# A change to a kernel

A Trainium2 kernel in raw Bass. Each change is traced through the code before it is run; then its result is given, and at the end why.

## The inputs

From the reference program:

~~~python
D_MODEL = 1024
BATCH = 1
SEQ = 1024
DEPTH = 1
DEC_BATCH = 8
DEC_SEQ = 1
PAST_LEN = 8192
PAGE_SIZE = 128
MIX_WIDTH = D_MODEL
SB_WIDTH = MIX_WIDTH // 2
SSM_WIDTH = MIX_WIDTH - SB_WIDTH
SB_HEAD_DIM = 64
SB_HEADS = SB_WIDTH // SB_HEAD_DIM
SB_BIAS_INIT = -8.0
SSM_GROUP = 16
SSM_GROUPS = SSM_WIDTH // SSM_GROUP
SSM_STATE = 64
D_FF = 2816
N_MEM = 256
X_HEADS = 4
X_HEAD_DIM = D_MODEL // X_HEADS
Q_BLOCK = 128
EPS = 1e-6
DT_MIN = 0.001
DT_MAX = 0.1
A_RE_CLIP = -1e-4
kernel_name = 'hymba_stickbreak_s5_macaron_step'
F32 = jnp.float32
~~~

The reference program's inputs, by name, type and shape:

~~~text
x_prompt: float32 [1, 1024, 1024]
x_sample: float32 [8, 1, 1024]
cache_k: float32 [1, 640, 128, 8, 64]
cache_v: float32 [1, 640, 128, 8, 64]
state_ssm_re: float32 [1, 8, 32, 64]
state_ssm_im: float32 [1, 8, 32, 64]
cache_mem_k: float32 [1, 8, 256, 4, 256]
cache_mem_v: float32 [1, 8, 256, 4, 256]
page_table: int32 [8, 64]
mem_prompt: float32 [1, 256, 1024]
g_ffn1: float32 [1, 1024]
w_ffn1_gate: float32 [1, 1024, 2816]
w_ffn1_up: float32 [1, 1024, 2816]
w_ffn1_down: float32 [1, 2816, 1024]
g_mix: float32 [1, 1024]
w_in: float32 [1, 1024, 2048]
sb_bias: float32 [1, 8]
ssm_a_re: float32 [1, 32, 64]
ssm_a_im: float32 [1, 32, 64]
ssm_log_dt: float32 [1, 32]
ssm_b_re: float32 [1, 32, 64, 16]
ssm_b_im: float32 [1, 32, 64, 16]
ssm_c_re: float32 [1, 32, 16, 64]
ssm_c_im: float32 [1, 32, 16, 64]
ssm_d: float32 [1, 512]
w_glu: float32 [1, 512, 512]
b_glu: float32 [1, 512]
g_sb_out: float32 [1, 512]
g_ssm_out: float32 [1, 512]
w_out: float32 [1, 1024, 1024]
g_xattn: float32 [1, 1024]
g_mem: float32 [1, 1024]
w_xq: float32 [1, 1024, 1024]
w_xk: float32 [1, 1024, 1024]
w_xv: float32 [1, 1024, 1024]
w_xo: float32 [1, 1024, 1024]
g_ffn2: float32 [1, 1024]
w_ffn2_gate: float32 [1, 1024, 2816]
w_ffn2_up: float32 [1, 1024, 2816]
w_ffn2_down: float32 [1, 2816, 1024]
g_final: float32 [1024]
~~~

## The kernel

This version passes the check below. Parts that the changes do not touch are left out, as marked.

~~~python
import math
from contextlib import ExitStack
import concourse.bass as bass
from concourse import mybir
from concourse.alu_op_type import AluOpType as ALU
F32 = mybir.dt.float32
F32R = mybir.dt.float32r
I32 = mybir.dt.int32
ACT = mybir.ActivationFunctionType
AX = mybir.AxisListType
ds = bass.ds
P = 128
# ... lines 13 to 16 left out
NT = NP + NS
# ... lines 18 to 26 left out
class Stream:
    def __init__(self, k, name, width=D, more=()):
# ... lines 29 to 31 left out
        self.begun = name in k.landed_ahead
        self.name, self.split_ahead, self.first = name, k.SPLIT_AHEAD.get(name, 0), k.FIRST_SLOT.get(name, 0)
        self.landed = list(k.landed_ahead[name]) if self.begun else []
# ... lines 35 to 39 left out
    def credits_dve(self, dve):
        dve.sem_inc(self.lo_done, self.ring)
    def load(self, eng, n, c, src, shape=None):
        if self.begun and isinstance(n, int) and n < RAW_RING:
# ... lines 44 to 54 left out
    def hi(self, act, n, c, turn, free=None, used=None):
# ... lines 56 to 61 left out
        if free is not None:
            act.wait_ge(free, used)
        act.activation(self.k.whi[(c + self.first) % W_RING][:, 0:self.width], self.slots[s][:, 0:self.width], ACT.Copy).then_inc(self.hi_done, 1)
    def lo(self, dve, n, c):
        dve.wait_ge(self.hi_done, n + 1)
        if isinstance(n, int) and n < self.split_ahead:
            dve.wait_ge(self.k.lo_ahead[self.name], n + 1)
            dve.sem_inc(self.lo_done, 1)
            return
        s = (c + self.first) % W_RING
        dve.tensor_tensor(self.k.wlo[s][:, 0:self.width], self.slots[self.slot(n, c)][:, 0:self.width],
                          self.k.whi[s][:, 0:self.width].bitcast(F32), ALU.subtract).then_inc(self.lo_done, 1)
# ... lines 74 to 90 left out
class Late:
    def __init__(self, k, name, tiles, src, gain, hi, lo, square=None, acc=None, root=None, mean=None, banks=(), blocks=KD,
                 first=1):
        self.k, self.tiles, self.src, self.gain, self.blocks, self.first_sums = k, tiles, src, gain, blocks, first
        self.has_root = root is not None
        self.hi_, self.lo_, self.square_, self.acc, self.root, self.mean_, self.banks = hi, lo, square, acc, root, mean, banks
# ... lines 97 to 106 left out
    def lo(self, v, m):
        t, k, t0, n = self.at(m)
        v.wait_ge(self.hi_done, m + 1)
        v.scalar_tensor_tensor(out=self.lo_[:, k, t0:t0 + n], in0=self.src(k, t0, n), scalar=self.gain(k),
                               in1=self.hi_[:, k, t0:t0 + n].bitcast(F32), op0=ALU.mult, op1=ALU.subtract).then_inc(self.lo_done, 1)
# ... lines 112 to 274 left out
class Project:
    def __init__(self, k, name, count, src, hi, lo, tiles, banks, blocks=KD, late=None, more=(), operand=None, prepared=False):
        self.prepared = prepared
        self.k, self.count, self.src, self.hi_, self.lo_, self.late, self.operand = k, count, src, hi, lo, late, operand
# ... lines 279 to 293 left out
    def credits_dve(self, v):
        self.w.credits_dve(v)
# ... lines 296 to 307 left out
            if not isinstance(n, int) or n + 3 < self.count:
                hi(n + 3, (c + 3) % 6, turn + ((c + 3) // 2 - c // 2))
            if beside:
                beside(n)
        if ahead:
            self.act_ahead(act)
        self.units(act, step)
    def weight_at(self, m):
        at = (0, 6, 12) if self.late.count() > 15 else (0, 3, 6)
        return at.index(m) if m in at else None
    def act_ahead(self, act):
        if not self.late or self.prepared:
            for n in range(3):
                self.w.hi(act, n, n, n // 2 + 1)
            return
        for m in range(self.late.count()):
            if (n := self.weight_at(m)) is not None:
                self.w.hi(act, n, n, n // 2 + 1)
            self.late.hi(act, m)
        if self.late.has_root:
            for t in range(len(self.tiles)):
                self.late.squares(act, t)
            for t in range(len(self.tiles)):
                self.late.roots(act, t)
    def dve_ahead(self, v):
        if not self.late or self.prepared:
            for n in range(3):
                self.w.lo(v, n, n)
            return
        self.w.lo(v, 0, 0)
        later = {self.late.count() - 4: 1, self.late.count() - 1: 2}
        for m in range(self.late.count()):
            self.late.lo(v, m)
            if m in later:
                self.w.lo(v, later[m], later[m])
        if self.late.has_root:
            for t in range(len(self.tiles)):
                self.late.adds(v, t)
    def dve(self, v, drain=None, ahead=True, beside=None):
        T = len(self.tiles)
        def step(n, c, turn):
            if drain:
                for t, (t0, size) in enumerate(self.tiles):
                    if self.late and self.late.has_root and not self.prepared and n == 0:
                        self.late.invert(v, t)
                    v.wait_ge(self.summed, n * T + (t + 1 + W_RING * T))
                    drain(n, c, t, t0, size, self.bank(c, t))
            if not isinstance(n, int) or n + 3 < self.count:
                self.w.lo(v, n + 3, (c + 3) % 6)
            if beside:
                beside(n)
        if ahead:
            self.dve_ahead(v)
        self.units(v, step)
    def pe(self, pe, beside=None):
        T = len(self.tiles)
        pe.sem_inc(self.summed, W_RING * T)
        def step(n, c, turn):
            self.w.ready(pe, n)
            for t, (t0, size) in enumerate(self.tiles):
                pe.wait_ge(self.drained, n * T + (t + 1))
                if self.operand and n == 0:
                    self.operand(pe, t)
                for k in range(self.blocks):
                    if self.late and not self.prepared and n == 0:
                        self.late.operand(pe, t, k)
                    i = three_passes(pe, self.k.ps[self.bank(c, t)][:, 0:size],
                                     self.k.whi[(c + self.w.first) % 3][:, k * P:(k + 1) * P],
                                     self.k.wlo[(c + self.w.first) % 3][:, k * P:(k + 1) * P],
                                     self.hi_[:, k, t0:t0 + size], self.lo_[:, k, t0:t0 + size], k == 0,
                                     k == self.blocks - 1)
                i.then_inc(self.summed, 1)
                if self.late and self.late.has_root and not self.prepared and n == self.late.first_sums:
                    self.late.sums(pe, t)
            if beside:
                beside(n)
        self.units(pe, step)
class Timetable:
    PER_GROUP = 12
    TICKS = 132
# ... lines 388 to 394 stand in the diff
    OWN = COLUMNS = VALUES + V_TICKS
    STORE = OWN + 1
    ROOM = (26, 22, 19, 29, 26, 29, 19, 29, 12, 19, 19, 19)
    def chunks(self, t):
        b, at = divmod(t, self.PERIOD)
        if b >= self.SCORED_HERE:
            return range(0)
        room = [self.ROOM[(b * self.PERIOD + x) % self.PER_GROUP] for x in range(self.PERIOD)]
        return range(b * self.CHUNKS + self.CHUNKS * sum(room[:at]) // sum(room),
                     b * self.CHUNKS + self.CHUNKS * sum(room[:at + 1]) // sum(room))
    def sample(self, t, after):
        b, rest = divmod(t - after + 1, self.PERIOD)
        return b - 1 if rest == 0 and 1 <= b <= self.SCORED_HERE else None
    def quads(self, t):
        b, at = divmod(t - self.VALUES - (self.PERIOD - 1), self.PERIOD)
        if not (0 <= b < self.WEIGHED_HERE and at < self.V_TICKS):
            return range(0)
        return range(b * self.QUADS + at * self.QUADS // self.V_TICKS,
                     b * self.QUADS + (at + 1) * self.QUADS // self.V_TICKS)
    def weighed(self, t, after):
        b = self.sample(t, after)
        return None if b is None or b >= self.WEIGHED_HERE else b
    def quads_before(self, t):
        return sum(len(self.quads(x)) for x in range(t))
class Decode:
    PAGES = 64
    KC = 2
    KR = 4
    VR = 8
    def __init__(self, k, name):
        self.k, a = k, k.a
        self.keys = a["cache_k"].rearrange("g p n -> p g n")
        self.values = a["cache_v"].rearrange("g p n -> p g n")
        self.kt = k.at(f"{name}_kt", [P, self.KR, self.KC * 512])
        self.vt = k.at(f"{name}_vt", [P, self.VR, 512])
        self.q = k.at(f"{name}_q", [P, 512])
        self.z = k.at(f"{name}_z", [P, 512])
        self.zb = k.at(f"{name}_zb", [P, 512])
        self.e = k.at(f"{name}_e", [P, 512])
        self.w = k.at(f"{name}_w", [P, 512])
        self.mask = k.at(f"{name}_mask", [P, 512])
        self.own = k.at(f"{name}_own", [P, 512])
        self.later_sb = self.own
        self.tri = k.at(f"{name}_tri", [P, P])
        self.bias = k.at(f"{name}_bias", [P, NS])
        self.pages = k.at(f"{name}_pages", [1, NS * self.PAGES], I32)
        self.tables_in = k.sem(f"{name}_tables_in")
        self.consts = k.sem(f"{name}_consts")
        self.q_in = k.sem(f"{name}_q_in")
        self.k_in = [k.sem(f"{name}_k_in{r}") for r in range(self.KR)]
        self.v_in = [k.sem(f"{name}_v_in{r}") for r in range(self.VR)]
        self.k_times_q = k.sem(f"{name}_k_times_q")
        self.scored = k.sem(f"{name}_scored")
        self.biased = k.sem(f"{name}_biased")
        self.kept = k.sem(f"{name}_kept")
        self.softplus_done = k.sem(f"{name}_softplus")
        self.sums = k.sem(f"{name}_sums")
        self.later = k.sem(f"{name}_later")
        self.within = k.sem(f"{name}_within")
        self.logw = k.sem(f"{name}_logw")
        self.weighted = k.sem(f"{name}_w_done")
        self.v_used = k.sem(f"{name}_v_used")
        self.own_done = k.sem(f"{name}_own_done")
        self.columns_done = k.sem(f"{name}_columns")
        self.stored = k.sem(f"{name}_stored")
    def load_tables(self, sp):
        sp.dma_start(self.pages[:, :], self.k.a["page_table"].rearrange("b g -> (b g)").rearrange("(a n) -> a n", a=1)).then_inc(self.tables_in, 16)
        sp.dma_start(self.bias[:, :], self.k.a["sb_bias"].rearrange("(a n) -> a n", a=1).to_broadcast([P, NS])).then_inc(self.tables_in, 16)
        sp.wait_ge(self.tables_in, 32)
    def load_k(self, sp, n):
        b, c = divmod(n, 32)
        if n >= self.KR:
            sp.wait_ge(self.scored, n - self.KR + 1)
        if c == 0:
            if b:
                sp.wait_ge(self.k_times_q, n)
            sp.dma_start(self.q[:, :], self.k.qs_dram[b:b + 1, :].to_broadcast([P, 512])).then_inc(self.q_in, 16)
        for j in range(self.KC):
            at = b * self.PAGES + c * self.KC + j
            page = sp.value_load(self.pages[0:1, at:at + 1], min_val=0, max_val=639)
# ... lines 475 to 567 left out
    def store(self, act, b):
        act.wait_ge(self.columns_done, b + 1)
        act.activation(self.k.osT[:, :, b:b + 1], self.k.ps[6][:, 0:4].rearrange("p (k a) -> p k a", a=1),
                       ACT.Copy).then_inc(self.stored, 1)
# ... lines 572 to 702 left out
class Values:
# ... lines 704 to 759 left out
    def store(self, act, b):
        act.wait_ge(self.columns_done, b + 1)
        act.activation(self.k.osT[:, :, self.FIRST + b:self.FIRST + b + 1],
                       self.k.ps[self.BANKS[b]][:, 0:4].rearrange("p (k a) -> p k a", a=1), ACT.Copy).then_inc(self.stored, 1)
class Kernel:
# ... lines 765 to 780 left out
    def persistent(self):
# ... lines 782 to 829 left out
        self.rows_out = self.sem("rows_out")
# ... lines 831 to 839 left out
    def samples_ahead(self):
# ... lines 841 to 918 left out
        with nc.Block() as block:
            @block.sync
            def _(sp):
# ... lines 922 to 935 left out
                for b, dst in enumerate((self.qs_dram, o["k_sample"], o["v_sample"], self.us_dram)):
                    sp.wait_ge(q["rows_sb"], b + 1)
                    sp.dma_start(dst, proj[:, b * 512:(b + 1) * 512]).then_inc(self.rows_out, 16)
# ... lines 939 to 1074 left out
            def _(v):
# ... lines 1076 to 1082 left out
                def tsc(out, x, s1, s2, op0, op1=None):
                    step(v.tensor_scalar(out, x, s1, s2, op0, op1) if op1 is not None else v.tensor_scalar(out, x, s1, None, op0))
# ... lines 1085 to 1175 left out
                def turn_more(n):
# ... lines 1177 to 1181 left out
                    if 2 * n < P:
# ... lines 1183 to 1185 left out
                        turn_by[:] = [nxt, turn_by[2], nxt] if cur is turn_by_start else [nxt, turn_by[2], turn_by[1]]
# ... lines 1187 to 1376 left out
                for c in range(8):
                    n = IN0 + c
                    if c == 4:
                        pe.wait_ge(q["p_scaled"], 2 * KD)
                    pe.wait_ge(landed[n % RING], 16 * (n // RING + 1))
                    for k in range(KD):
                        r = 32 * (k % 4)
                        i = mm(ps[BANKS_IN[c // 2]][r:r + 32, c % 2 * CH:(c % 2 + 1) * CH], hT[:, 1, k], wide_view(n)[:, k], start=k < 4, stop=k >= 4)
                    i.then_inc(q["used"], 1)
                    if c % 2 and c > 1:
                        out_rows(c // 2 - 1)
                out_rows(3)
    def ffn1(self):
        nc, a, ps = self.nc, self.a, self.ps
        self.cursor = self.arena
        name, tiles, gate, up, down = "ffn", PROMPT_TILES, a["w_ffn1_gate"], a["w_ffn1_up"], a["w_ffn1_down"]
        T, N, GROUPS, DOWNS, DR = 2, NP, FF // 256, 2 * KD, 2
        plan = Timetable()
        hhi, hlo = self.hhi, self.hlo
        self.cursor += 2 * 4 * KD * N
        ghi = self.at(f"{name}_ghi", [P, 2, N], F32R)
        glo = self.at(f"{name}_glo", [P, 2, N], F32R)
        sg = self.at(f"{name}_silu", [P, T, 512])
        gt = self.at(f"{name}_g", [P, T, 512])
        GATE, UP = (0, 1), (2, 3)
        DOWN = (4, 5, 2, 3, 0, 1, 4, 5, 2, 3, 0, 1, 2, 3, 4, 5)
        last_down = lambda bank: max(m for m in range(DOWNS) if DOWN[m] == bank)
        d = Decode(self, name)
        w = Stream(self, name)
        gate_ps = self.sem(f"{name}_gate_ps")
        up_ps = self.sem(f"{name}_up_ps")
        silu = self.sem(f"{name}_silu")
        g_done = self.sem(f"{name}_g_done")
        g_hi = self.sem(f"{name}_g_hi")
        g_lo = self.sem(f"{name}_g_lo")
        down_ps = self.sem(f"{name}_down_ps")
        drained = self.sem(f"{name}_drained")
        units = [("gate", 0, 0)]
        for i in range(GROUPS):
            units += [("up", i, 0), ("gate", i, 1), ("up", i, 1)]
            if i < GROUPS - 1:
                units += [("gate", i + 1, 0)]
            units += [("down", i, 0), ("down", i, 1)]
        number = {u: n for n, u in enumerate(units)}
        def weight_unit(n):
            kind, i, f = units[n]
            if kind == "down":
                return down.rearrange("(b p) n -> p b n", p=P)[:, i * 2 + f:i * 2 + f + 1, :], 1
            return (gate if kind == "gate" else up).rearrange("(k p) n -> p k n", p=P)[:, :, (i * 2 + f) * P:(i * 2 + f + 1) * P], 8
        def split_in(t):
            i, at = divmod(t, plan.PER_GROUP)
            n = {0: 2, 1: 3, 2: 4, 4: 5, 6: 6, 8: 7}.get(at)
            return [] if n is None or i * 6 + n >= len(units) else [i * 6 + n]
        def freed(n):
            kind, i, f = units[n - 3]
            if kind == "down":
                return down_ps, i * DOWNS + DOWNS + 1
            return (gate_ps if kind == "gate" else up_ps), i * (2 * T) + (f + 1) * T
        ticks = range(plan.TICKS)
        with nc.Block() as block:
            @block.sync
            def _(sp):
                def load(n):
                    if n < len(units):
                        src, parts = weight_unit(n)
                        w.load(sp, n, n % 6, src, parts)
                load(0)
                load(1)
                sp.wait_ge(self.rows_out, 64)
                d.load_tables(sp)
                load(2)
                load(3)
                for n in range(d.KR):
                    d.load_k(sp, n)
                for t in ticks:
                    for n in split_in(t):
                        load(n + RAW_RING)
                    for n in plan.chunks(t):
                        if n + d.KR < plan.SCORED_HERE * plan.CHUNKS:
                            d.load_k(sp, n + d.KR)
# ... lines 1457 to 1465 stand in the diff
                        begun = n + 1
            @block.scalar
            def _(act):
                act.sem_inc(silu, T)
                w.hi(act, 0, 0, 1)
                w.hi(act, 1, 1, 1)
                def hi(n):
                    w.hi(act, n, n % 6, n // 2 + 1, *(freed(n) if n >= 3 else (None, None)))
                def silu_tile(i, f, t):
                    act.wait_ge(gate_ps, i * (2 * T) + (f * T + t + 1))
                    act.wait_ge(g_done, i * (2 * T) + (f * T + t + 1))
                    act.activation(sg[:, t], ps[GATE[t]], ACT.Silu).then_inc(silu, 1)
                def g_hi_tile(i, f, t):
                    act.wait_ge(g_done, i * (2 * T) + (f * T + t + 1 + T))
                    act.wait_ge(down_ps, i * DOWNS + 1)
                    act.activation(ghi[:, f, t * 512:(t + 1) * 512], gt[:, t], ACT.Copy).then_inc(g_hi, 1)
                def beside(t):
                    if (b := plan.sample(t, plan.KEEP)) is not None:
# ... lines 1484 to 1495 stand in the diff
                        g_hi_tile(i, 1, at - 6)
                    for n in split_in(t):
                        hi(n)
                    if at in (3, 4):
                        silu_tile(i, 1, at - 3)
                    elif at in (7, 8) and i + 1 < GROUPS:
                        silu_tile(i + 1, 0, at - 7)
                    beside(t)
                for t in range(plan.TICKS, plan.TICKS + plan.PERIOD):
                    beside(t)
# ... lines 1506 to 1517 stand in the diff
                    v.wait_ge(g_lo, i * (2 * T) + (f * T + t + 1))
                    v.tensor_tensor(gt[:, t], sg[:, t], ps[UP[t]], ALU.mult).then_inc(g_done, 1)
                def g_lo_tile(i, f, t):
                    v.wait_ge(g_hi, i * (2 * T) + (f * T + t + 1))
                    part = slice(t * 512, (t + 1) * 512)
                    v.tensor_tensor(glo[:, f, part], gt[:, t], ghi[:, f, part].bitcast(F32), ALU.subtract).then_inc(g_lo, 1)
                def beside(t):
                    if (b := plan.sample(t, plan.SOFT)) is not None:
                        d.softplus(v, b)
                    if (b := plan.sample(t, plan.LATER)) is not None:
                        d.later_pages(v, b)
                    if (b := plan.sample(t, plan.LOGW)) is not None:
                        d.log_weights(v, b)
                    if (b := plan.weighed(t, plan.OWN)) is not None:
                        d.own_heads(v, b)
                def drain(i, m):
                    tile, k = divmod(m, KD)
                    x = self.xT[:, k, tile * 512:(tile + 1) * 512]
                    v.wait_ge(down_ps, i * DOWNS + (m + 2))
                    v.scalar_tensor_tensor(out=x, in0=ps[DOWN[m]], scalar=0.5, in1=x, op0=ALU.mult,
                                           op1=ALU.add).then_inc(drained, 1)
                for t in ticks:
                    i, at = divmod(t, plan.PER_GROUP)
                    chunks = iter(plan.chunks(t))
                    tiles_down = iter(range(4 * (at - 8), 4 * (at - 7)) if at >= 8 else ())
                    def drain_next():
                        m = next(tiles_down, None)
                        if m is not None:
                            drain(i, m)
                    def score_next():
                        n = next(chunks, None)
                        if n is not None:
                            d.score(v, n)
                            drain_next()
                            d.score_heads(v, n)
                            drain_next()
                    if at in (1, 2):
# ... lines 1555 to 1562 stand in the diff
                        g_lo_tile(i, 0, at - 2)
                    elif at in (6, 7):
                        g_lo_tile(i, 1, at - 6)
                    score_next()
                    score_next()
                    for m in tiles_down:
                        drain(i, m)
                    if (b := plan.sample(t, 0)) is not None:
                        d.add_bias(v, b)
                for t in range(plan.TICKS, plan.TICKS + plan.PERIOD):
                    beside(t)
            @block.tensor
            def _(pe):
                pe.sem_inc(down_ps, 1)
                def unit_tile(kind, i, f, t):
                    is_up = kind == "up"
                    n = number[kind, i, f]
                    if t == 0:
                        w.ready(pe, n)
                    pe.wait_ge(g_done if is_up else silu, i * (2 * T) + (f * T + t + 1))
                    bank = (UP if is_up else GATE)[t]
                    if is_up and f == 0 and i:
                        pe.wait_ge(drained, (i - 1) * DOWNS + last_down(bank) + 1)
                    elif not is_up and f == 1 and i:
                        pe.wait_ge(drained, (i - 1) * DOWNS + last_down(bank) + 1)
                    for k in range(KD):
                        last = three_passes(pe, ps[bank], self.whi[n % 3][:, k * P:(k + 1) * P],
                                            self.wlo[n % 3][:, k * P:(k + 1) * P], hhi[:, k, t * 512:(t + 1) * 512],
                                            hlo[:, k, t * 512:(t + 1) * 512], k == 0, k == KD - 1)
                    last.then_inc(up_ps if is_up else gate_ps, 1)
                def down_tile(i, m):
                    t, k = divmod(m, KD)
                    n0 = number["down", i, 0]
                    if m == 0:
                        w.ready(pe, n0)
                        w.ready(pe, n0 + 1)
                    if k == 0:
                        pe.wait_ge(g_lo, i * (2 * T) + (2 * T + t + 1))
                    before = [x for x in range(m) if DOWN[x] == DOWN[m]]
                    if before:
                        pe.wait_ge(drained, i * DOWNS + before[-1] + 1)
                    elif DOWN[m] in GATE:
                        units_of_gate = min(2 * i + 3, 2 * GROUPS)
                        pe.wait_ge(silu, units_of_gate * T + DOWN[m] - GATE[0] + 1)
                    elif DOWN[m] in UP:
                        pe.wait_ge(g_done, i * (2 * T) + (T + DOWN[m] - UP[0] + 1 + T))
                    elif i:
                        pe.wait_ge(drained, (i - 1) * DOWNS + last_down(DOWN[m]) + 1)
                    for f in range(2):
                        j = three_passes(pe, ps[DOWN[m]], self.whi[(n0 + f) % 3][:, k * P:(k + 1) * P],
                                         self.wlo[(n0 + f) % 3][:, k * P:(k + 1) * P], ghi[:, f, t * 512:(t + 1) * 512],
                                         glo[:, f, t * 512:(t + 1) * 512], f == 0, f == 1)
                    j.then_inc(down_ps, 1)
                def beside(t):
                    for n in plan.quads(t):
                        d.weigh(pe, n)
                    if (b := plan.weighed(t, plan.COLUMNS)) is not None:
                        d.columns(pe, b)
                    if (b := plan.sample(t, plan.SUMS)) is not None:
                        d.page_sums(pe, b)
                    if (b := plan.sample(t, plan.TRI)) is not None:
                        d.within_page(pe, b)
                unit_tile("gate", 0, 0, 0)
                unit_tile("gate", 0, 0, 1)
                for t in ticks:
                    i, at = divmod(t, plan.PER_GROUP)
                    if at < 6:
                        unit_tile(("up", "gate", "up")[at // 2], i, (0, 1, 1)[at // 2], at % 2)
                    elif at < 8:
                        if i + 1 < GROUPS:
                            unit_tile("gate", i + 1, 0, at - 6)
                    else:
                        for m in range(4 * (at - 8), 4 * (at - 7)):
                            down_tile(i, m)
                    beside(t)
                for t in range(plan.TICKS, plan.TICKS + plan.PERIOD):
                    beside(t)
    def seven_operands(self, name):
        H, KH = NT // 2, KD // 2
        block = KH * H * 4 / 1024
        where = {"b11": (4, 5), "t2": (6, 7), "t3": (0, 1), "t4": (2, 12), "b21": (3, 8), "t1": (9, 13), "b22": (10, 11)}
        hi = [self.place(f"{name}_{x}_hi", [P, KH, H], block * h, F32R) for x, (h, _) in where.items()]
        lo = [self.place(f"{name}_{x}_lo", [P, KH, H], block * l, F32R) for x, (_, l) in where.items()]
        sums = {x: self.place(f"{name}_{x}", [P, KH, H], block * (16 if x == "t3" else l)) for x, (_, l) in where.items()}
        return hi, lo, [sums[x] for x in where], self.place(f"{name}_acc", [P, 3, 344], 14 * block)
    def seven_ahead(self, proj, gain):
        tiles = ALL_TILES
        H, KH = NT // 2, KD // 2
        B11, T2, T3, T4, _, T1, _ = range(7)
        hi, lo, total, acc = self.seven = self.seven_operands("ffn2")
# ... lines 1653 to 1674 left out
        def dve(v):
            def beside(n):
                k = n % KH
                if n >= KH:
# ... lines 1679 to 1688 left out
                    v.tensor_tensor(lo[T2][:, k], total[T2][:, k], hi[T2][:, k].bitcast(F32), ALU.subtract).then_inc(t2_lo, 1)
# ... lines 1690 to 1696 left out
                if n < KH:
                    v.wait_ge(b11_hi, k + 1)
                    v.scalar_tensor_tensor(out=lo[B11][:, k], in0=x[:, k, 0:H], scalar=g(k), in1=hi[B11][:, k].bitcast(F32), op0=ALU.mult,
# ... lines 1700 to 1705 left out
    def ffn_by_seven(self, name, gate, up, down, gain):
# ... lines 1707 to 1711 left out
        H, S, KH = NT // 2, NT // 4, KD // 2
# ... lines 1713 to 1761 left out
        with self.nc.Block() as block:
# ... lines 1763 to 1874 left out
            def _(v):
# ... lines 1876 to 1904 left out
                def combine(i, n, out, in0, in1, op=ALU.add, done=None):
                    if done is not None:
# ... lines 1907 to 2029 left out
            def _(pe):
                def product(i, ph, j, free=None, count=0):
# ... lines 2032 to 2034 left out
                    if free is not None:
# ... lines 2036 to 2096 left out
    def project_in(self):
# ... lines 2098 to 2112 left out
        with nc.Block() as block:
# ... lines 2114 to 2128 left out
            def _(v):
                proj.credits_dve(v)
# ... lines 2131 to 2391 left out
    def ssm(self):
# ... lines 2393 to 2446 left out
        with nc.Block() as block:
# ... lines 2448 to 2475 left out
            def _(act):
# ... lines 2477 to 2517 left out
                for b in range(Values.COUNT):
                    late_v.store(act, b)
# ... lines 2520 to 2543 left out
            def _(v):
                glu.credits_dve(v)
# ... lines 2546 to 2562 left out
                H = T // 2
# ... lines 2564 to 2607 left out
                for n in range(2):
                    glu.w.lo(v, n, n)
                for t_, (t0, n) in enumerate(ALL_TILES):
# ... lines 2611 to 2613 left out
                    if t_ == 0:
                        glu.w.lo(v, 2, 2)
                v.wait_ge(q["ystores"], 64)
                v.wait_ge(q["taken"], kinds["turn"] + 9)
                def beside_gate(n):
                    if n == 0:
                        for m in range(KD):
                            m_late.lo(v, m)
# ... lines 2622 to 2633 left out
            def _(pe):
# ... lines 2635 to 2651 left out
                def weigh(count):
                    for _ in range(count):
                        n = next(quads_of_values, None)
                        if n is not None:
# ... lines 2656 to 2724 left out
    def memory(self):
# ... lines 2726 to 2745 left out
        with nc.Block() as block:
# ... lines 2747 to 2773 left out
            def _(v):
                proj.credits_dve(v)
# ... lines 2776 to 2809 left out
    def add_product(self, name, weight, hi, lo, next_stage, late=None, after=None, ahead=None):
        nc, a = self.nc, self.a
        proj = Project(self, name, KD, lambda n, c, half: a[weight].rearrange("(k p) n -> p k n", p=P)[:, :, ds(n * P, P)],
                       hi, lo, ALL_TILES, [0, 1, 2, 3, 4, 5], late=late)
        act_ahead, dve_ahead = ahead(proj) if ahead else (None, None)
        with nc.Block() as block:
# ... lines 2816 to 2825 left out
            def _(v):
                proj.credits_dve(v)
# ... lines 2828 to 2835 left out
    def mix(self):
        place = self.place
        hi = place("mix_hi", [P, KD, NT], 0, F32R)
        lo = place("mix_lo", [P, KD, NT], 81, F32R)
        late = Late(self, "mix_n", ALL_TILES, lambda k, t0, n: (self.oT, self.ossm)[k // 4][:, k % 4, t0:t0 + n],
                    lambda k: self.gains[:, 6, k:k + 1], hi, lo)
        self.add_product("mix", "w_out", hi, lo, "xq", late, lambda sp: sp.wait_ge(self.memory_stored, 32))
    def cross_queries(self):
# ... lines 2844 to 2855 left out
        with nc.Block() as block:
# ... lines 2857 to 2863 left out
            def _(v):
                proj.credits_dve(v)
# ... lines 2866 to 3138 left out
~~~

## The check

Each version is built for the chip and then run in the instruction-level simulator with its race detector on. The run must end, and the outputs must be finite and agree with the reference within bounds. A version can fail by a data race, a semaphore race, a deadlock, NaN or inf, wrong values, a read of memory that it has not written, or a refusal by the build. The simulator fills memory that was never written with NaN and refuses most reads of bytes that still belong to an earlier tile.

## Change 1, to the kernel above

~~~diff
--- before.py
+++ after.py
@@ -388,7 +388,7 @@
     PERIOD = 17
     CHUNKS = 32
     QUADS = 16
-    V_TICKS = 15
+    V_TICKS = 16
     SCORED_HERE = 7
     WEIGHED_HERE = 6
     KEEP, SOFT, SUMS, LATER, TRI, LOGW, WEIGH, VALUES = range(1, 9)
@@ -1457,9 +1457,15 @@
                 w.next_stage(sp, len(units), "in")
             @block.gpsimd
             def _(pool):
+                w.credits_dve(pool)
+                w.lo(pool, 0, 0)
+                begun = 0
+                pool.wait_ge(self.rows_out, 64)
+                w.lo(pool, 1, 1)
                 d.prepare(pool)
-                begun = 0
                 for t in ticks:
+                    for n in split_in(t):
+                        w.lo(pool, n, n % 6)
                     until = min(4 * plan.quads_before(t) + d.VR, plan.WEIGHED_HERE * d.PAGES)
                     for n in range(begun, until if t >= plan.PERIOD + 2 else 0):
                         d.load_v(pool, n)
@@ -1484,12 +1490,12 @@
                         d.log_keep(act, b)
                     if (b := plan.sample(t, plan.WEIGH)) is not None:
                         d.weights(act, b)
-                    if (b := plan.weighed(t, plan.STORE)) is not None:
-                        d.store(act, b)
                 silu_tile(0, 0, 0)
                 silu_tile(0, 0, 1)
                 for t in ticks:
                     i, at = divmod(t, plan.PER_GROUP)
+                    if (b := plan.weighed(t, plan.STORE)) is not None:
+                        d.store(act, b)
                     if at in (2, 3):
                         g_hi_tile(i, 0, at - 2)
                     elif at in (6, 7):
@@ -1506,12 +1512,8 @@
                 act.wait_ge(self.weights_kept, 16 * (plan.SCORED_HERE - plan.WEIGHED_HERE))
             @block.vector
             def _(v):
-                w.credits_dve(v)
                 v.sem_inc(g_done, T)
                 v.sem_inc(g_lo, T)
-                w.lo(v, 0, 0)
-                v.wait_ge(self.rows_out, 64)
-                w.lo(v, 1, 1)
                 def g_tile(i, f, t):
                     v.wait_ge(up_ps, i * (2 * T) + (f * T + t + 1))
                     v.wait_ge(silu, i * (2 * T) + (f * T + t + 1 + T))
@@ -1555,8 +1557,6 @@
                         g_tile(i, 0, at - 1)
                     elif at in (5, 6):
                         g_tile(i, 1, at - 5)
-                    for n in split_in(t):
-                        w.lo(v, n, n % 6)
                     beside(t)
                     score_next()
                     if at in (2, 3):
~~~

### Trace

1. Hunks.
   - `V_TICKS` 15→16: moves `OWN`, `COLUMNS`, `STORE` and the spread of `quads`, which also feeds `quads_before`.
   - gpsimd: gains `w.credits_dve`, `w.lo` for 0, 1 and each `split_in(t)`, and `wait_ge(self.rows_out, 64)`; `d.prepare` moves behind the credits, `w.lo` for 0 and 1 and that wait. Touches `wlo`, `lo_done`, `hi_done`.
   - scalar: `d.store` moves from `beside` to the head of each tick. Touches PSUM bank 6, `osT`, `columns_done`, `stored`.
   - vector: loses the credits, the splits and the `rows_out` wait.
   - No shape or allocation changes.

2. Timetable. `VALUES` is 8, so `COLUMNS` = 24 and `STORE` = 25. `quads` starts at t = 17b+24, with at = 0..15 and one quad per tick. Sample 0 runs 24..39, sample 1 starts at 41, sample 5 runs 109..124. `sample(t, after)` fires at t = 17(b+1)+after-1, so columns and own fall at 40+17b and store at 41+17b. All 16 quads come before columns. Since 16 < 17, no samples overlap.

3. Is a store lost by leaving `beside`, which also runs at 132..148? The last weighed sample, b = 5, stores at 41+85 = 126, below `TICKS` = 132. All six stores are issued, at 41, 58, 75, 92, 109, 126. This closes.

4. Does the later own collide in `self.own`, which is also `later_sb`? `LATER` is 4: tick 20+17b, so 37 for b=1 and 54 for b=2. `LOGW` is 6: tick 39 for b=1. `own_heads` for b=0 is now at 40, after the log-weights read of 39, and columns at 40 precedes the write of 54. Before, own and logw shared tick 39 with logw first. The vector order of the two is kept. The bodies are left out, but their semaphore counts go by sample and their relative order is unchanged.

5. Does the later columns hit another bank-6 user? PE sums for b=1 fall at 36, tri at 38, the next sums at 53. Columns at 40 and store at 41 lie between. `store` waits `columns_done, b + 1` before it reads `ps[6]`. The first weigh of the next sample is at PE tick 41, after its unit tiles; in the old order it was also after columns. The waits inside `weigh` and `columns` are left out; nothing printed alters them.

6. Can the store at the head of an ACT tick deadlock? At 41, ACT waits for PE tick 40, which waits for own in vector tick 40 and PE quads through 39. Units needed by PE at at=4 use silu work from earlier ticks. The store ticks have at = 5, 10, 3, 8, 1, 6. At 3 (t=75), `g_hi_tile(i,0,1)` waits behind the store, which needs PE 74 and vector `beside` 74. Vector at 74 (at=2) does g_tile, then beside, then g_lo; its previous g_lo(0) belongs to tick 74, not 73. None needs ACT tick 75. At 8 (t=92), silu tile 1 of the next gate follows the store; its first PE user is `down_tile` m=5 in at=9. At 6 (t=126), `g_hi_tile(i,1,0)` is first needed by the PE at at=8. Closed.

7. Pool split order. `w.lo(pool, n)` waits `hi_done, n + 1`. Before overwriting whi slot n%3, ACT waits `freed(n)`, the end of PE unit n-3, so the wlo write is ordered through `hi_done`. At n=8, `freed` uses unit 5 (down 0,0): `down_ps` 17, the credit plus all 16 tiles. Raw-slot reuse still goes through the same `lo_done`, now raised by one engine only, credit first.

8. Can the V loads on Pool hold a split too long? With `until` = 4·quads_before(t)+8 and eight slots, tick t's loads need quads of ticks below t, so PE through t-1. Splits stand before them. Unit 6i+2 splits at at=0 and is used at 2; 6 splits at 6 and is used at 8; 7 splits at 8 and is used at the next 0. PE tick u needs Pool's split of at most u-2, behind loads needing PE u-4 or less. Sync's reload at t waits the split at t, which needs PE t-1 through `freed`; chunks for vector t-1 were issued earlier. No cycle.

9. The removed vector wait on `rows_out`: can vector now overwrite `proj` while the four DMAs read it? The first chunk's operands come from sync, which waits `rows_out, 64` before `load_tables` and `load_k`. `g_tile` waits `up_ps`, whose unit 1 needs Pool's `w.lo(pool, 1, 1)`, itself after the wait. Both vector paths remain ordered. The wait inside `score` is left out, but its data cannot exist earlier. `prepare` now runs after the wait, which only delays it; Pool's lo(0) precedes the wait, as vector's did.

10. Legality. Pool's subtract reads and writes SBUF only: slots, whi, wlo. The Trainium skill bars GPSIMD from PSUM but allows `TENSOR_TENSOR`; each core handles its own 16 partitions, and the inputs come from DMA and ACT, so its warning about cores reading each other's output does not apply. Sharing the port with vector costs time only.

11. Weighing: no fault is found. The riskiest new access is Pool's write to `wlo`, closed by `dve.wait_ge(self.hi_done, n + 1)` behind `freed(n)`; next is the dropped `rows_out` wait, closed by unit 1's dependence on Pool. The remaining risk lies in left-out Decode bodies. The forecast is a pass.

Verdict before the run: it passes the check (chance of passing: 82 in 100).

### Result

The version passed the check. It also gave the right result on a Trainium2 chip.

## Why change 1 passed

A near version failed with a semaphore race:

~~~text
SemaphoreRace: Pool (I-8469) increments semaphore 166:ffn_lo_done from 3 to 4 and is not ordered after PE (I-16602)'s wait for it >= 3, which can be met by DVE (I-14904) (incremented it to 2), DVE (I-14909) (incremented it to 3) and also by DVE (I-14904) (incremented it to 2) and this update: on hardware the wait may pass after either.
~~~

From that version to this one:

~~~diff
--- before.py
+++ after.py
@@ -1458,8 +1458,10 @@
             @block.gpsimd
             def _(pool):
-                d.prepare(pool)
+                w.credits_dve(pool)
+                w.lo(pool, 0, 0)
                 begun = 0
                 pool.wait_ge(self.rows_out, 64)
                 w.lo(pool, 1, 1)
+                d.prepare(pool)
                 for t in ticks:
                     for n in split_in(t):
@@ -1511,8 +1513,6 @@
             @block.vector
             def _(v):
-                w.credits_dve(v)
                 v.sem_inc(g_done, T)
                 v.sem_inc(g_lo, T)
-                w.lo(v, 0, 0)
                 def g_tile(i, f, t):
                     v.wait_ge(up_ps, i * (2 * T) + (f * T + t + 1))
~~~

The easiest place to break was `ffn_lo_done`, a counter that moved from the vector engine to Pool. `w.ready` waits on its value; its body is not printed. A value names one split only if each increment that a wait for it does not count, but that could help meet it in place of one that it counts, is ordered after that wait or after the increments that it counts, as the increments in Pool's queue are in this version.

In the near version, the vector engine ran `w.credits_dve(v)` and `w.lo(v, 0, 0)` while Pool ran `w.lo(pool, 1, 1)`. The message has DVE I-14904 raising the count to 2 (likely the credit) and I-14909 to 3 (likely split 0). PE I-16602 waits for 3, which the first DVE update plus Pool's I-8469 can also meet. The printed waits ahead of Pool's split 1 that surely apply are for `hi_done` and `rows_out`, and no printed line makes either follow vector's split 0; the message confirms that the order is missing. The PE's wait for 3 could then pass before vector's split 0 is counted.

Here `w.credits_dve(pool)`, `w.lo(pool, 0, 0)`, `w.lo(pool, 1, 1)` and the `split_in` loop all stand on Pool, so the count meets each value by one update only. The deciding rule is that an increment which a wait does not count, but which could help meet it in place of one that it counts, must be ordered after that wait or after the increments that it counts.

The order against `rows_out` also holds: Pool's split 1 follows the wait, and vector's `g_tile` needs `up_ps` from unit 1. Own and columns of sample 0 now fall at tick 40 and its store at 41, after sample 1's log-weights at 39 and before sample 2's sums at 53 and its later-pages write at 54. The version passed in the simulator and gave the right result on the chip.

The trace in hindsight. The forecast was right. Step 7 decided it: `lo_done` is "now raised by one engine only, credit first", the very property the near version lacks, though the step did not spell out the race of a split counter. The recount of ticks 24..39, 40, 41 and 126, of the store phases 5, 10, 3, 8, 1, 6 and of `down_ps` 17 agrees with the code. Steps 4, 5 and 9 rested on left-out bodies in `Decode`, and step 7 on the unprinted raw-slot wait. The result settles these doubts for this version.

To carry over. When a producer's work moves to another engine, move every increment of its counting semaphore, the initial credit and the first hand-placed items included; otherwise list which increments from each engine could meet each wait.
